# A change to a kernel

A Trainium2 kernel in raw Bass. Each change is traced through the code before it is run; then its result is given, and at the end why.

## The inputs

From the reference program:

~~~python
D_MODEL = 1024
BATCH = 1
SEQ = 256
DEPTH = 2
N_MIXERS = 2
SB_HEADS = 16
SB_HEAD_DIM = D_MODEL // SB_HEADS
SB_BLOCK = 128
RET_HEADS = 4
RET_QK_DIM = D_MODEL // RET_HEADS
RET_V_DIM = 2 * D_MODEL // RET_HEADS
RET_CHUNK = 128
ROPE_BASE = 10000.0
MLP_HIDDEN = 4 * D_MODEL
RMS_EPS = 1e-6
GN_EPS = 1e-6
N_SB_LAYERS = (DEPTH + N_MIXERS - 1) // N_MIXERS
N_RET_LAYERS = DEPTH // N_MIXERS
F32 = jnp.float32
N_A_LAYERS = DEPTH // 2
N_B_LAYERS = DEPTH - N_A_LAYERS
EPS = 1e-6
NEG_INF = -1e30
ROPE_THETA = 10000.0
GLA_HEADS = 4
GLA_DK = D_MODEL // (2 * GLA_HEADS)
GLA_DV = D_MODEL // GLA_HEADS
GLA_GATE_RANK = 16
GLA_TAU = 16.0
GLA_CHUNK = 64
GLA_IN = 2 * GLA_HEADS * GLA_DK + 2 * GLA_HEADS * GLA_DV + GLA_GATE_RANK
NSA_HEADS = 16
NSA_KV_HEADS = 4
NSA_GROUP = NSA_HEADS // NSA_KV_HEADS
NSA_HEAD_DIM = D_MODEL // NSA_HEADS
CMP_BLOCK = 32
CMP_STRIDE = 16
CMP_HIDDEN = 4 * NSA_HEAD_DIM
SEL_BLOCK = 64
SEL_TOPK = 16
WINDOW = 512
NSA_QCHUNK = 32
FFN_DIM = 2816
def setup_inputs(seed=0):
    out = dict(first_inputs(seed))
    for name, value in second_inputs(seed + 1).items():
        if name != "x":
            out[name + "_2"] = value
    return out
def setup_inputs(seed=0):
    import zlib
    import numpy as np
    out = dict(_drawn_inputs(seed))
    spreads = {}
    factors = {'norm_ffn_2': 3.129,
     'gla_norm_2': 4.837,
     'kv_norm_2': 8.0,
     'cmp_pe_k_2': 64.0,
     'cmp_pe_v_2': 64.0,
     'ffn_conv_b_2': 3.095,
     'norm_final_2': 8.678}
    for name, (base, spread) in spreads.items():
        noise = np.random.default_rng([zlib.crc32(name.encode()), seed]).standard_normal(out[name].shape)
        drawn = base * np.exp(spread * noise) if base else spread * noise
        out[name] = __import__('jax').numpy.asarray(drawn.astype(out[name].dtype))
    for name, factor in factors.items():
        out[name] = (out[name] * factor).astype(out[name].dtype)
    return out
~~~

## The kernel

This version passes the check below. Parts that the changes do not touch are left out, as marked.

~~~python
import numpy as np
import concourse.bass as bass
from concourse import mybir
F32 = mybir.dt.float32
F32R = mybir.dt.float32r
I32 = mybir.dt.int32
ALU = mybir.AluOpType
ACT = mybir.ActivationFunctionType
AX = mybir.AxisListType
T = 256
D = 1024
P = 128
TT = T // P
KT = D // P
# ... lines 15 to 21 left out
MLP_C = 4 * D // 512
FFN_TILES = 2816 // P
FFN_C = FFN_TILES // 2
CMP = 16
# ... lines 26 to 44 left out
C_CADD = C_CAUSAL + 384
# ... lines 46 to 48 left out
G_SB = 0
G_MLP = (16, 80)
# ... lines 51 to 56 left out
def build(nc, ws, small, narrow, tables, decay, rows, x_in, out):
    from contextlib import ExitStack
    ctx = ExitStack()
    with ctx:
        def sb(name, shape, dt=F32):
            return ctx.enter_context(nc.sbuf_tensor(name, shape, dt))
        def sem(name):
            return ctx.enter_context(nc.semaphore(name))
# ... lines 65 to 71 stand in the diff
        tab = sb("tab", [P, TAB])
        rowg = sb("rowg", [P, D])
        stat = sb("stat", [P, 96])
        power = sb("power", [P, 16])
        ones = sb("ones", [P, P])
        arena = sb("arena", [P, ARENA])
        ps = ctx.enter_context(nc.psum_tensor("ps", [P, 8, 512], F32))
# ... lines 79 to 83 left out
        def region(at, *dims):
            n = int(np.prod(dims))
            assert at + n <= ARENA, (at, n)
            v = arena[:, at:at + n]
            if len(dims) == 2:
                v = v.rearrange("p (a b) -> p a b", b=dims[1])
            if len(dims) == 3:
                v = v.rearrange("p (a b c) -> p a b c", b=dims[1], c=dims[2])
            return v
        xs = region(0, TT, D)
        out_junk = region(8192, TT, D)
        rt_scale, scale = region(12288, T), region(17024, T)
        narrow_raw = region(8192, N_TOTAL)
# ... lines 97 to 102 stand in the diff
        sb_left = region(9216, 2, 384)
        sb_a = [region(9984 + 768 * s, 2, 384) for s in range(2)]
        sb_at = [region(11520 + 768 * s, 2, 384) for s in range(2)]
        rt_q, rt_k = region(0, KT, T), region(2048, KT, T)
# ... lines 107 to 140 left out
        ns_q, ns_qr = region(10496, KT, T), region(12544, KT, T)
        ns_t2 = [region(14592, 2, T), region(15616, 2, T)]
        ns_gt, ns_pre = region(15104, T), region(15104, 2, T)
        ns_h = region(15616, 4, 2, 64)
        ns_kc = region(16128, NSA_KV, 2 * CMP)
        ns_hv = region(16256, 2, 2, P)
# ... lines 147 to 153 stand in the diff
        loaded, rest_loaded, narrow_in = sem("small_loaded"), sem("small_rest_loaded"), sem("narrow_loaded")
        x_loaded = [[sem(f"x_loaded{t}{c}") for c in range(2)] for t in range(TT)]
        quarter_done = sem("quarter_of_stage_done")
# ... lines 157 to 159 left out
        done = sem("piece_done")
# ... lines 161 to 164 left out
        scale_done, scale_ready = sem("token_scale_spread"), sem("token_scale_ready")
        gains_ready, ones_ready = sem("gains_ready"), sem("ones_ready")
        xT_hi, xT_lo = sem("xT_hi"), sem("xT_lo")
        h_ready = sem("h_ready")
        pow_ready = sem("power_ready")
        act_step, dve_step = sem("act_step"), sem("dve_step")
# ... lines 171 to 176 stand in the diff
        def plus(n, turn, each):
            return n if turn is None else turn * each + n
        class Hidden:
# ... lines 180 to 182 left out
            def up(self, c):
                return self.g0 + 2 * c + self.dn * max(c - self.ahead, 0)
# ... lines 185 to 195 left out
        mlp_h = [Hidden(g, MLP_C, 2, 1, 2, 1) for g in G_MLP]
# ... lines 197 to 199 left out
        SCALE_OF = {0: 0, 2: 1, 5: 2, 6: 3, 7: 4, 8: 5}
# ... lines 201 to 282 left out
        nsa_pT = sem("nsa_pT")
        nsa_pT_copied = sem("nsa_pT_copied")
# ... lines 285 to 293 stand in the diff
            def x_half(t, c):
                v = slice(c * 512, (c + 1) * 512)
                sp.dma_start(h[:, t, v], x_in[t * P:(t + 1) * P, v]).then_inc(x_loaded[t][c], 16)
            def stream(q, turn=None):
                if turn is not None or q >= RAW:
                    sp.wait_ge(lo_ready, plus(q - RAW + 1, turn, RAW))
                g, c = q // 2, (q % 2) * HALF
                src = ws[g][:, c:c + HALF] if turn is None else \
# ... lines 302 to 324 left out
        def _(pool):
# ... lines 326 to 343 left out
            for u in range(8):
                dst = rt_q if u < 4 else rt_k
# ... lines 346 to 349 left out
                gp.tensor_tensor(v[:, 1, :], b[:, 0:T], a[:, T:2 * T], ALU.add).then_inc(ret_qk, 1)
# ... lines 351 to 422 left out
        def _(pe):
            mm = nc.tensor.matmul
# ... lines 425 to 427 left out
            def turn_over(n, t, base=4, part=range(KT)):
                for k in part:
                    if n == 0 and k % 4 == 0:
                        pe.wait_ge(x_loaded[t][k // 4], 16)
                    elif n not in (0, "7b") and k % 4 == 0:
                        pe.wait_ge(h_ready, H_AT[4 if n == 5 else n] - 3 + 2 * t + k // 4)
                    if t == 1 and k % 2 == 0:
                        pe.wait_ge(xT_lo, xt_at(n, 0, k // 2))
                    r = nc.tensor.transpose(ps[:, base + k // 2, t * T + (k % 2) * P:t * T + (k % 2 + 1) * P],
                                            h[:, t, k * P:(k + 1) * P], ident)
                    if k % 2 == 1:
                        r.then_inc(xt_done, 1)
            lower, upper = range(KT // 2), range(KT // 2, KT)
            def x_tiles(n, k, t=1):
                if k % 2 == 0:
                    pe.wait_ge(xT_lo, xt_at(n, t, k // 2))
            def spread(n, b=2):
                if n == 5:
                    pe.wait_ge(fold_ready, 1)
                else:
                    pe.wait_ge(rstd_ready, 2 * n + 2)
                for t in range(TT):
                    v = (rfold if n == 5 else rstd)[:, t:t + 1].broadcast_to([P, P])
                    r = nc.tensor.transpose(ps[:, b, t * P:(t + 1) * P], v, ident)
                r.then_inc(scale_done, 1)
            def split(g, e):
                pe.wait_ge(lo_ready, 2 * g + e + 1)
            def mm3(o, lh, ll, rh, rl, start, stop):
                mm(o, lh, rh, start=start, stop=False, skip_group_check=True)
                mm(o, lh, rl, start=False, stop=False, skip_group_check=True)
                return mm(o, ll, rh, start=False, stop=stop, skip_group_check=True)
            def transposed(g, b, first=None, mid=None, src=(x_hi, x_lo)):
                s = g % RING
                for j in range(2):
                    if j == 1 and mid is not None:
                        mid()
                    for k in range(KT):
                        if j == 0 and k % 4 == 0:
                            split(g, k // 4)
                        if first is not None and j == 0:
                            x_tiles(first, k)
                        c = k * 256 + j * P
# ... lines 470 to 489 stand in the diff
                    s = (g + e) % RING
                    for t in range(TT):
                        if e == 0 and waits[t] is not None:
                            pe.wait_ge(*waits[t])
                        for k in range(4):
                            if t == 0 and k % 2 == 0:
                                split(g + e, k // 2)
                            x = 4 * e + k
                            if first is not None:
                                x_tiles(first, x, t)
# ... lines 500 to 504 left out
                        if t == 1:
                            r.then_inc(done, 1)
                        if then is not None and (e, t) in then:
                            then[e, t]()
            def add(g, tiles, t, k, first, last, src=(y_hi, y_lo)):
# ... lines 510 to 514 left out
            def accumulate(g, tiles, first, mid=None, src=(y_hi, y_lo)):
# ... lines 516 to 521 left out
                r.then_inc(done, 1)
            def close(pieces, n, waits=(None, None), src=(y_hi, y_lo)):
                for i, (g, tiles) in enumerate(pieces):
                    for k in range(2):
                        split(g, k)
                        if waits[k] is not None:
# ... lines 528 to 530 left out
                for c in range(2):
                    for i, (g, tiles) in enumerate(pieces):
                        end = i == len(pieces) - 1
                        for k in range(2):
                            at = k * D + c * 512
# ... lines 536 to 540 left out
                            if c == 1 and k == 1:
                                r.then_inc(done, 1)
                            if n is None:
                                continue
                            if len(pieces) == 1:
                                if c == 0 and k == 1:
                                    turn_over(n, 0)
                                if c == 1 and k == 0:
                                    turn_over(n, 1, part=lower)
                            elif i == 0 and k == 1:
                                if c == 0:
                                    turn_over(n, 0)
                                else:
                                    turn_over(n, 1, part=lower)
# ... lines 555 to 568 stand in the diff
                    pe.wait_ge(ready, at + 2 * c + 2)
                    if c == 0 and n in SCALE_OF:
                        pe.wait_ge(scale_ready, SCALE_OF[n] + 1)
                    pieces = [(st.down(c_) + i, st.tiles(c_)[2 * i:2 * i + 2])
                              for c_ in range(c if c < st.chunks - 1 else st.chunks - st.closing, c + 1)
                              for i in range(st.dn)]
                    if c == st.chunks - 1:
                        close(pieces, following)
                    else:
                        for i, (g, tiles) in enumerate(pieces):
                            accumulate(g, tiles, c == 0 and i == 0)
                st.run(up, down)
# ... lines 581 to 590 left out
            turn_over(0, 0, part=lower)
            for _ in range(12):
                mm(ps[:, 3, 0:P], ones[:, :], ones[:, :], start=True, stop=True, skip_group_check=True)
            def sb_first(g, banks):
                def quarter(t, q):
                    for x in (2 * q, 2 * q + 1):
                        s, k = (g + q // 2) % RING, x % 4
                        x_tiles(0, x, t)
                        r = mm3(ps[:, banks[t], :], x_hi[:, x, t * P:(t + 1) * P], x_lo[:, x, t * P:(t + 1) * P],
# ... lines 600 to 615 stand in the diff
                quarter(1, 3).then_inc(done, 1)
            def sb_z_(p):
                pe.wait_ge(sb_qk, 2 * (p // 2) + 2)
                if p >= 2:
                    pe.wait_ge(sb_out_copied, p - 1)
                for i in range(2):
                    b, o = 4 + 2 * (p % 2) + i, 64 * i
                    mm(ps[:, b, 0:P], sb_q[o:o + 64, p, 0:P], sb_k[o:o + 64, p, 0:P], start=True, stop=True,
                       skip_group_check=True)
                    r = mm(ps[:, b, P:384], sb_q[o:o + 64, p, P:T], sb_k[o:o + 64, p, :], start=False, stop=True,
                           skip_group_check=True)
# ... lines 627 to 634 left out
            def sb_av(p):
                pe.wait_ge(sb_turned_in, p + 1)
                pe.wait_ge(sb_v_in, 2 if p < 4 else 4)
                for i in range(2):
                    c, a = (2 * p + i) * 64, sb_at[p % 2][:, i, :]
                    o0, o1 = (ps[64 * i:64 * i + 64, 4 + 2 * (p % 2) + t, 384:512] for t in range(TT))
                    mm(o0, sb_v[:, 0, c:c + 64], a[:, 0:P], start=True, stop=True, skip_group_check=True)
                    mm(o1, sb_v[:, 0, c:c + 64], a[:, P:T], start=True, stop=False, skip_group_check=True)
                    r = mm(o1, sb_v[:, 1, c:c + 64], a[:, T:384], start=False, stop=True, skip_group_check=True)
                r.then_inc(sb_out, 1)
            def sb_next(p):
                if p + 1 < 6:
# ... lines 647 to 655 stand in the diff
            transposed(G_SB + 5, 1)
            sb_next(0)
            transposed(G_SB + 6, 2, mid=lambda: sb_av(0))
            sb_next(1)
            transposed(G_SB + 7, 3, mid=lambda: sb_av(1))
# ... lines 661 to 663 left out
            natural(G_SB + 8, (0, 1), ((sb_qk, 3), (sb_qk, 4)),
# ... lines 665 to 677 left out
            for t in range(TT):
                for k in range(2):
                    if t == 0:
                        split(G_SB + 14, k)
                    pe.wait_ge(sb_out_copied, 6)
                    r = add(G_SB + 14, (4, 5), t, k, False, False)
                if t == 0:
                    sb_av(6)
                    sb_turn(7)
# ... lines 687 to 693 stand in the diff
                if u >= 4:
                    pe.wait_ge(ret_freed, u - 3)
                transposed(G_RET + 2 + u, 4 + u % 4)
            def ret_score():
                for hd in range(RET_HEADS):
                    for k in range(2):
                        mm(ps[:, hd, 0:T], rt_k[:, 2 * hd + k, 0:P], rt_q[:, 2 * hd + k, :], start=k == 0, stop=k == 1)
                    for k in range(2):
                        r = mm(ps[:, hd, T:384], rt_k[:, 2 * hd + k, P:T], rt_q[:, 2 * hd + k, P:T],
# ... lines 703 to 733 left out
            accumulate(G_RET + 25, (2, 3), False, mid=lambda: ret_turn(2))
            accumulate(G_RET + 26, (4, 5), False)
            accumulate(G_RET + 27, (6, 7), False, mid=lambda: ret_turn(3))
            pe.wait_ge(ret_yT_lo, 6)
            accumulate(G_RET + 28, (0, 1), False)
# ... lines 739 to 745 stand in the diff
                    for j in range(2):
                        c = S_ALPHA + (2 * i + j) * P
                        r = mm(ps[:, (7, 4)[i], j * T:(j + 1) * T], sm[0:16, c:c + P], gl_low, start=True, stop=True,
                               skip_group_check=True)
                    r.then_inc(gla_small_proj, 1)
            def gla_level_(p, l):
# ... lines 752 to 758 left out
                elif p == 0:
                    pe.wait_ge(scale_ready, SCALE_OF[5] + 1)
                else:
                    pe.wait_ge(gla_alpha, 2)
                for i in range(2):
                    hd = 2 * p + i
                    for t in range(TT):
                        at = 2 * i + t
# ... lines 767 to 779 left out
            def gla_out(p):
# ... lines 781 to 783 left out
                for i in range(2):
                    hd = 2 * p + i
                    for t in range(TT):
# ... lines 787 to 790 left out
                        r = mm(o, gl_a[:, hd, t * P:(t + 1) * P], v[:, t, :], start=t == 0, stop=True,
                               skip_group_check=True)
# ... lines 793 to 840 left out
            pe.wait_ge(scale_ready, SCALE_OF[7] + 1)
# ... lines 842 to 847 left out
            def ns_swap(i):
# ... lines 849 to 853 left out
                mm(ps[:, b, :], swap, src, start=True, stop=True).then_inc(nsa_swapped, 1)
            def ns_first(i, e):
# ... lines 856 to 864 left out
                r.then_inc(done, 1)
# ... lines 866 to 883 left out
            def ns_cmp_qk(c):
# ... lines 885 to 888 left out
                for t in range(TT):
                    for j in range(4):
                        pr, at = 4 * c + j, j * 2 * CMP
# ... lines 892 to 900 left out
            def ns_qk(it):
                pr, br = it // 2, it % 2
# ... lines 903 to 909 left out
                pe.wait_ge(nsa_roped, pr // 2 + 1)
# ... lines 911 to 930 left out
            def ns_pv(pr):
                pe.wait_ge(nsa_pT_copied, max(2 * pr + 2, 4))
                pe.wait_ge(nsa_pT_copied2, max(2 * pr + 2, 4))
                pe.wait_ge(nsa_cmp_pT_copied, pr // 4 + 1)
                if pr:
                    pe.wait_ge(nsa_oT_lo, pr)
# ... lines 937 to 949 left out
            def ns_fill():
# ... lines 951 to 959 left out
                if n % 4 == 3:
                    r.then_inc(done, 1)
# ... lines 962 to 1017 left out
        def _(act):
# ... lines 1019 to 1025 left out
            def sumsq(n):
                for t in range(TT):
                    if n > 0:
                        act.wait_ge(h_ready, H_AT[n] - (2 if n != 5 else 1) * (1 - t))
                    A(xs[:, t, :], h[:, t, :], ACT.Square, accum_out=ssq[:, t:t + 1]).then_inc(ss_ready, 1)
            def hi_half(q):
                c = (q % 2) * HALF
                act.wait_ge(weights_in[q % RAW], 16 * (q // RAW + 1))
                A(w_hi[:, q // 2 % RING, c:c + HALF], ring[:, q % RAW, :], ACT.Copy).then_inc(hi_ready, 1)
            def hi(g):
                hi_half(2 * g)
                hi_half(2 * g + 1)
            def refill(g):
                if g + RING < G_END:
                    act.wait_ge(done, g + 1)
# ... lines 1041 to 1044 left out
            def tiles(n, t, dst=x_hi, base=4, part=range(4)):
                for b in part:
                    act.wait_ge(xt_done, xt_at(n, t, b))
                    for k in (2 * b, 2 * b + 1):
                        r = A(dst[:, k, t * P:(t + 1) * P], ps[:, base + b, t * T + (k % 2) * P:t * T + (k % 2 + 1) * P],
                              ACT.Copy, scale=gain(n, k))
                    r.then_inc(xT_hi, 1)
            def norm(n, *late):
                tiles(n, 0)
                tiles(n, 1)
                for g in late[:-1]:
                    refill(g)
                sumsq(4 if n == 5 else n)
# ... lines 1058 to 1069 stand in the diff
                        act.wait_ge(narrow_in, 16)
# ... lines 1071 to 1084 stand in the diff
                    if c < st.chunks - st.closing:
                        for i in range(st.dn):
# ... lines 1087 to 1093 stand in the diff
                def par(u, j):
                    c = S_CONV + n * FFN_TILES * 8 + 8 * u + j
                    return sm[:, c:c + 1]
                def product_hi(u):
                    act.wait_ge(pr, at + u + 1)
# ... lines 1099 to 1105 stand in the diff
                        r.then_inc(base, 1)
                        if u:
                            product_hi(u - 1)
                        refill(st.up(c) + u % 2)
                        act.wait_ge(conv_done, at + u + 1)
                        A(silu[:, u % 2, :], conv[:, u % 2, 0, :], ACT.Silu).then_inc(sl, 1)
                    if u == units - 1:
                        product_hi(u)
                def down(c):
                    if c < st.chunks - st.closing:
# ... lines 1116 to 1120 left out
            tiles(0, 0, part=(0, 1))
            hi_half(0)
            hi_half(1)
            tiles(0, 1, part=(0, 1))
            tiles(0, 0, part=(2, 3))
            hi_half(2)
            tiles(0, 1, part=(2, 3))
            hi_half(3)
# ... lines 1129 to 1136 stand in the diff
            act.wait_ge(rstd_ready, 2)
            for t in range(TT):
                evac(t, G_SB + 1, sb_v[:, t, 0:512], sb_v_in, scale=rstd[:, t:t + 1])
            act.wait_ge(scale_done, 1)
            A(scale, ps[:, 4, 0:T], ACT.Copy).then_inc(scale_ready, 1)
            for g in range(1, 4):
                refill(G_SB + g)
            def pair_banks(p):
                return ps[:, 4 + 2 * (p % 2):6 + 2 * (p % 2), 0:384]
            def sb_sigmoids(p):
                act.wait_ge(sb_z, p + 1)
                A(sb_keep[p % 2], pair_banks(p), ACT.Sigmoid, scale=-1.0).then_inc(sb_kept, 1)
                A(sb_sig[p % 2], pair_banks(p), ACT.Sigmoid).then_inc(sb_taken, 1)
            def sb_copy(p):
                act.wait_ge(sb_turned, p + 1)
                A(sb_at[p % 2], pair_banks(p), ACT.Copy).then_inc(sb_turned_in, 1)
            def sb_hi(p):
                act.wait_ge(sb_out, p + 1)
                A(y_hi[:, p, :].rearrange("p (t q) -> p t q", q=P), ps[:, 4 + 2 * (p % 2):6 + 2 * (p % 2), 384:512],
                  ACT.Copy).then_inc(sb_out_hi, 1)
# ... lines 1157 to 1191 left out
            def ret_scale(hd):
                act.wait_ge(ret_rstd, hd + 1)
                for t in range(TT):
                    v = rt_g[:, t, hd * 512:(hd + 1) * 512]
                    A(v, v, ACT.Copy, scale=rs8[:, 2 * hd + t:2 * hd + t + 1]).then_inc(ret_y, 1)
            def ret_turned(hd):
                for j in range(2):
                    g = 2 * hd + j
                    act.wait_ge(ret_transposed, g + 1)
                    if g >= 4:
                        act.wait_ge(done, G_RET + 24 + g - 4 + 1)
# ... lines 1203 to 1244 left out
            A(gl_x[:, :, :], gl_x[:, :, :], ACT.Exp, scale=-1.0 / 16.0).then_inc(gla_decay, 1)
# ... lines 1246 to 1255 left out
            def gla_across_(p):
                act.wait_ge(gla_level[p], 9)
                A(gl_across[:, 2 * p:2 * p + 2, :], ps[:, gl_bank[p][0], 0:T].rearrange("p (a t) -> p a t", t=P),
                  ACT.Copy).then_inc(gla_across_in, 1)
# ... lines 1260 to 1305 left out
            def ns_inner_(i):
                act.wait_ge(done, G_NSA + 9 + 2 * i)
                A(ns_pre[0:60, i, :], ps[0:60, 2 + i, 0:256], ACT.Copy).then_inc(nsa_inner_hidden, 1)
            def ns_gelu_square():
                for i in range(2):
                    act.wait_ge(nsa_hidden, i + 1)
                    x = ps[:, 2 + i, 256:384].rearrange("p (c n) -> p c n", n=64)[:, :, 0:60]
                    A(ns_h[:, i, :, 0:60], x, ACT.Square).then_inc(nsa_square, 1)
            def ns_gelu_tanh():
                for i in range(2):
                    act.wait_ge(nsa_inner, i + 1)
                    A(ns_h[:, i, :, 0:60], ns_h[:, i, :, 0:60], ACT.Tanh, scale=0.7978845608028654).then_inc(nsa_tanh, 1)
# ... lines 1318 to 1327 left out
            def ns_cmp_copy(c):
                act.wait_ge(nsa_cmp_pT, c + 1)
                A(ns_cp[:, 2 * c:2 * c + 2, :], ns_cmp_at, ACT.Copy).then_inc(nsa_cmp_pT_copied, 1)
# ... lines 1331 to 1338 left out
            def ns_copy(it):
# ... lines 1340 to 1342 left out
                A(ns_p[it % 4][:, 0, :], ps[:, 6, 0:384], ACT.Copy).then_inc(nsa_pT_copied, 1)
            def ns_hi(pr):
                act.wait_ge(nsa_o, pr + 1)
                A(x_hi[:, pr, :].rearrange("p (t n) -> p t n", n=P), ns_o, ACT.Copy).then_inc(nsa_oT_hi, 1)
# ... lines 1347 to 1360 left out
            for i in range(2):
                act.wait_ge(nsa_blocks_f32, i + 1)
                A(ns_xh[:, i, :, :], ns_x[:, i, :, :], ACT.Copy).then_inc(nsa_blocks_hi, 1)
# ... lines 1364 to 1370 left out
            A(ns_gate[:, :, :], ps[:, 1, T:T + 128].rearrange("p (t n) -> p t n", n=64)[:, :, 0:48],
              ACT.Copy).then_inc(nsa_gate_in, 1)
# ... lines 1373 to 1411 left out
            def out_square(t, c):
                act.wait_ge(h_ready, H_AT[9] - 3 + 2 * t + c)
                v = slice(c * 512, (c + 1) * 512)
                A(out_junk[:, t, v], h[:, t, v], ACT.Square, accum_out=ss8[:, 2 * t + c:2 * t + c + 1]).then_inc(ss_ready, 1)
            def out_scale(t):
# ... lines 1417 to 1419 left out
                A(v, v, ACT.Copy, scale=rstd[:, t:t + 1]).then_inc(xs_ready[0], 1)
# ... lines 1421 to 1427 left out
        def _(dve):
# ... lines 1429 to 1434 left out
            def mean_square(n, t):
                dve.wait_ge(ss_ready, 2 * n + t + 1)
                V.tensor_scalar(msq[:, t:t + 1], ssq[:, t:t + 1], 1.0 / D, EPS, ALU.mult, ALU.add).then_inc(ms_ready, 1)
# ... lines 1438 to 1442 left out
            def lo(g):
                lo_half(2 * g)
                lo_half(2 * g + 1)
# ... lines 1446 to 1477 left out
            def scaled(dst, src, sc, by=1.0):
                return V.scalar_tensor_tensor(dst, src.rearrange("p (a t) -> p a t", t=T), by,
                                              sc.unsqueeze(1).broadcast_to([P, 2, T]), ALU.mult, ALU.mult)
            def y_pair(i, b, ready):
                V.tensor_tensor(y_lo[:, i:i + 2, :], ps[:, b, :].rearrange("p (a t) -> p a t", t=T),
                                y_hi[:, i:i + 2, :].bitcast(F32), ALU.subtract).then_inc(ready, 1)
            def natural_norm(n, row, dst, ready):
                dve.wait_ge(row_in, 16 * (row + 1))
                dve.wait_ge(rstd_ready, 2 * n)
                for t in range(TT):
# ... lines 1488 to 1490 left out
                    V.scalar_tensor_tensor(dst[:, t, :], h[:, t, :], rstd[:, t:t + 1], rowg[:, :],
                                           ALU.mult, ALU.mult).then_inc(ready, 1)
            def residual_part(n, g, t, c):
                if t == 0 or c == 0:
                    dve.wait_ge(quarter_done, 2 * residuals[0] - 1 + t)
                else:
                    dve.wait_ge(done, g + 1)
# ... lines 1498 to 1503 left out
            def residual(n, g, following, early=False):
# ... lines 1505 to 1511 left out
                    residual_part(n, g, 1, 0)
                tiles(following, 1, part=(0, 1))
# ... lines 1514 to 1520 stand in the diff
                        dve.wait_ge(rest_loaded, 16)
# ... lines 1522 to 1532 stand in the diff
                        refill(st.up(c) + u % 2)
                def down(c):
                    if c < st.chunks - st.closing:
                        for i in range(st.dn):
# ... lines 1537 to 1543 stand in the diff
                def par(u, j):
                    c = S_CONV + n * FFN_TILES * 8 + 8 * u + j
                    return sm[:, c:c + 1]
# ... lines 1547 to 1551 left out
                def product(u):
                    dve.wait_ge(sl, at + u + 1)
                    V.tensor_tensor(prod[:, u % 2, :], silu[:, u % 2, :], conv[:, u % 2, 1, :], ALU.mult).then_inc(pr, 1)
                def product_lo(u):
                    dve.wait_ge(pr, at + u + 1)
                    dve.wait_ge(hh, at + u + 1)
                    i = st.tiles(u // 2)[u % 2]
                    V.tensor_tensor(y_lo[:, i, :], prod[:, u % 2, :], y_hi[:, i, :].bitcast(F32), ALU.subtract)\
                     .then_inc(ready, 1)
# ... lines 1561 to 1574 stand in the diff
                            V.scalar_tensor_tensor(v, conv_in[:, u % 2, e, 0:T - 1], par(u, 2 + e), v,
                                                   ALU.mult, ALU.add).then_inc(tap, 1)
                        dve.wait_ge(tap, 2 * (at + u) + 2)
                        for e in range(2):
                            v = conv[:, u % 2, e, 2:T]
                            r = V.scalar_tensor_tensor(v, conv_in[:, u % 2, e, 0:T - 2], par(u, e), v,
                                                       ALU.mult, ALU.add)
                        r.then_inc(conv_done, 1)
                    if u == units - 1:
                        product(u)
                        product_lo(u)
# ... lines 1586 to 1588 left out
                dve.wait_ge(scale_ready, SCALE_OF[6 if n == 0 else 8] + 1)
# ... lines 1590 to 1593 left out
            V.tensor_tensor(v, v, sm[:, S_GAIN + (GAINS - 1) * KT:S_GAIN + GAINS * KT], ALU.mult).then_inc(gains_ready, 1)
# ... lines 1595 to 1597 left out
            tiles(0, 0, part=(0, 1))
            lo_half(0)
            lo_half(1)
            tiles(0, 1, part=(0, 1))
            tiles(0, 0, part=(2, 3))
# ... lines 1603 to 1610 stand in the diff
                dve.wait_ge(done, G_SB + g + 1)
                u = j // 2
                scaled((sb_k if j % 2 else sb_q)[:, 2 * u:2 * u + 2, :], ps[:, b, :], scale, 1.0 if j % 2 else 0.125)\
                    .then_inc(sb_qk, 1)
            dead = tab[:, C_DEAD:C_DEAD + 384][:, ::-1].unsqueeze(1).broadcast_to([P, 2, 384])
# ... lines 1616 to 1627 left out
            def out_copy(p):
                dve.wait_ge(sb_out_hi, p + 1)
                V.tensor_tensor(y_lo[:, p, :].rearrange("p (t q) -> p t q", q=P),
                                ps[:, 4 + 2 * (p % 2):6 + 2 * (p % 2), 384:512],
                                y_hi[:, p, :].bitcast(F32).rearrange("p (t q) -> p t q", q=P),
# ... lines 1633 to 1642 stand in the diff
            sb_unit(2)
            refill(G_SB + 4)
            sb_unit(3)
            for p in range(6):
# ... lines 1647 to 1649 left out
                refill(G_SB + 5 + p)
# ... lines 1651 to 1667 left out
            dve.wait_ge(scale_ready, SCALE_OF[2] + 1)
# ... lines 1669 to 1672 left out
            for u in range(8):
                dve.wait_ge(done, G_RET + 2 + u + 1)
# ... lines 1675 to 1728 left out
            dve.wait_ge(scale_ready, SCALE_OF[5] + 1)
            dve.wait_ge(gla_small_proj, 1)
            V.tensor_tensor(gl_low, ps[0:16, 4, 0:T], scale[0:16, :], ALU.mult).then_inc(gla_low_in, 1)
            def gla_unit(u):
                dve.wait_ge(done, G_GLA + 2 + u + 1)
# ... lines 1734 to 1753 left out
            def gla_copy(p, l):
# ... lines 1755 to 1758 left out
                dst, src = gl_a[:, 2 * p:2 * p + 2, :].rearrange("p a (t n) -> p (a t) n", n=P), ps[:, gl_bank[p][l % 2], :]
                if l == 0:
                    m, src = m.unsqueeze(1).broadcast_to([P, 4, P]), src.rearrange("p (a n) -> p a n", n=P)
                else:
# ... lines 1763 to 1765 left out
                    dst = dst.rearrange("p a (b c m) -> p a b c m", c=2, m=h_)[:, :, :, 1, :]
                    src = src[:, 0:T].rearrange("p (a b m) -> p a b m", b=64 // h_, m=h_)
                V.copy_predicated(dst, m, src).then_inc(gla_copied[p], 1)
# ... lines 1769 to 1839 left out
            dve.wait_ge(scale_ready, SCALE_OF[7] + 1)
            def ns_unit(u):
                dve.wait_ge(done, G_NSA + 2 + u + 1)
                scaled(ns_kvs[:, u, :, :] if u < 2 else ns_k[:, u - 2, :, :], ps[:, 4 + u, :], scale).then_inc(nsa_kv, 1)
            def ns_queries(u):
                dve.wait_ge(done, G_NSA + (7 if u == 0 else 11 + u))
                scaled(ns_q[:, 2 * u:2 * u + 2, :], ps[:, u % 2, :], scale, 0.125).then_inc(nsa_q_in, 1)
# ... lines 1847 to 1853 left out
            def ns_rope(u):
# ... lines 1855 to 1858 left out
                V.tensor_tensor(v, v, ns_t2[0], ALU.add).then_inc(nsa_roped, 1)
# ... lines 1860 to 1866 left out
            def ns_gelu():
# ... lines 1868 to 1877 left out
                for g in range(2):
                    for c in range(2):
                        src = ns_h[:, 3, c, :].rearrange("p (a n) -> p a n", n=CMP)[:, 2 * g:2 * g + 2, :]
                        dst = ns_hv[:, g, c, :].rearrange("p (a b n) -> p a b n", b=4, n=CMP)
                        r = V.tensor_copy(dst, src.unsqueeze(2).broadcast_to([P, 2, 4, CMP]))
                r.then_inc(nsa_gelu, 1)
            def ns_cmp_values():
                dve.wait_ge(nsa_cmp_kv, 2)
                dve.wait_ge(nsa_kd, 2)
                for g in range(2):
                    V.tensor_tensor(ns_vbd[:, g, :, :],
                                    ps[:, 3, 384 + g * 64:384 + (g + 1) * 64].unsqueeze(1).broadcast_to([P, 8, 64]),
                                    tab[:, C_BD:C_BD + 8].unsqueeze(2).broadcast_to([P, 8, 64]), ALU.mult).then_inc(nsa_vbd, 1)
# ... lines 1891 to 1893 left out
            def ns_cmp_scores(c):
                s, m, _ = ns_cmp(c)
                dve.wait_ge(nsa_cmp_scores, c + 1)
                add = tab[:, C_CADD:C_CADD + TT * CMP].rearrange("p (t n) -> p t n", n=CMP)
                V.tensor_tensor(s, ns_cmp_at.rearrange("p t (h n) -> p t h n", n=CMP),
                                add.unsqueeze(2).broadcast_to([P, TT, 8, CMP]), ALU.add).then_inc(nsa_cmp_scores_copied, 1)
                dve.wait_ge(nsa_cmp_scores_copied, c + 1)
                link(V.tensor_reduce(m, s, AX.X, ALU.max))
                V.tensor_tensor(s, s, m.unsqueeze(3).broadcast_to([P, TT, 8, CMP]), ALU.subtract).then_inc(nsa_cmp_shifted, 1)
            def ns_cmp_p(c):
# ... lines 1904 to 1910 left out
                V.tensor_tensor(s, s, l.unsqueeze(3).broadcast_to([P, TT, 8, CMP]), ALU.mult).then_inc(nsa_cmp_p, 1)
# ... lines 1912 to 1924 left out
            def ns_coef(it):
# ... lines 1926 to 1930 left out
                pr, br = it // 2, it % 2
# ... lines 1932 to 1935 left out
            def ns_lo(pr):
                dve.wait_ge(nsa_oT_hi, pr + 1)
# ... lines 1938 to 1970 left out
            V.tensor_tensor(ns_gt[0:48, :], ps[0:48, 1, 0:T], scale[0:48, :], ALU.mult).then_inc(nsa_gate_scaled, 1)
# ... lines 1972 to 2033 left out
            def out_mean_square(t, c):
# ... lines 2035 to 2038 left out
                else:
                    V.scalar_tensor_tensor(m, s, 1.0 / D, m, ALU.mult, ALU.add).then_inc(ms_ready, 1)
# ... lines 2041 to 2067 left out
    for at in (0, T):
# ... lines 2069 to 2100 left out
def kernel(**inputs):
# ... lines 2102 to 2112 left out
    def hidden(up, down, chunks, dn, ahead):
        for c in range(chunks + ahead):
            if c < chunks:
                for ix in up(c):
                    cols(*ix)
            if c >= ahead:
                for i in range(dn):
                    rows_(down, 256 * (dn * (c - ahead) + i))
    def mlp(n):
# ... lines 2122 to 2128 left out
    def mixer(w, n_cols, n_both, out, first=0):
# ... lines 2130 to 2205 left out
~~~

## The check

Each version is built for the chip and then run in the instruction-level simulator with its race detector on. The run must end, and the outputs must be finite and agree with the reference within bounds. A version can fail by a data race, a semaphore race, a deadlock, NaN or inf, wrong values, a read of memory that it has not written, or a refusal by the build. The simulator fills memory that was never written with NaN and refuses most reads of bytes that still belong to an earlier tile.

## Change 1, to the kernel above

~~~diff
--- before.py
+++ after.py
@@ -65,7 +65,8 @@
         ring = sb("ring", [P, RAW, HALF])
         w_hi, w_lo = sb("w_hi", [P, RING, PIECE], F32R), sb("w_lo", [P, RING, PIECE], F32R)
         h = sb("h", [P, TT, D])
-        x_hi, x_lo = sb("x_hi", [P, KT, T], F32R), sb("x_lo", [P, KT, T], F32R)
+        x_both = sb("x_both", [P, KT, 2, T], F32R)
+        x_hi, x_lo = x_both[:, :, 0, :], x_both[:, :, 1, :]
         y_hi, y_lo = sb("y_hi", [P, KT, T], F32R), sb("y_lo", [P, KT, T], F32R)
         n_hi, n_lo = sb("n_hi", [P, N_TOTAL], F32R), sb("n_lo", [P, N_TOTAL], F32R)
         sm = sb("sm", [P, S_TOTAL])
@@ -97,6 +98,7 @@
         relu, square = region(2048, 2, 512), region(5120, 2, 512)
         conv, conv_in = region(3072, 2, 2, T), region(6144, 2, 2, T)
         silu, prod = region(4096, 2, T), region(4608, 2, T)
+        conv_small = region(2048, 2, 2, T)
         sb_q, sb_k, sb_v = region(0, KT, T), region(2048, KT, T), region(4096, TT, D)
         sb_keep = [region(6144 + 768 * s, 2, 384) for s in range(2)]
         sb_sig = [region(7680 + 768 * s, 2, 384) for s in range(2)]
@@ -147,7 +149,8 @@
         ns_gate = region(16768, TT, 48)
         ns_m, ns_l, ns_f = (region(16864 + 8 * j, 2, 2, 2) for j in range(3))
         ns_cm, ns_cl = region(16896, TT, 16), region(16928, TT, 16)
-        ns_xhf, ns_xlf = (x[:, :, :].rearrange("p a t -> p (a t)") for x in (x_hi, x_lo))
+        ns_xf = x_both[:, :, :, :].rearrange("p a b t -> p (a b t)")
+        ns_xhf, ns_xlf = ns_xf[:, 0:KT * T], ns_xf[:, KT * T:2 * KT * T]
         ns_xh, ns_xl = (x[:, 0:1920].rearrange("p (i l n) -> p i l n", i=2, n=60) for x in (ns_xhf, ns_xlf))
         ns_cmp_at = ps[:, 4:6, 384:512]
         ns_o = ps[:, 6:8, 384:512]
@@ -171,6 +174,8 @@
         stored = sem("stored")
         def bank(u):
             return u if u < 2 else 4 + u % 4
+        def pair_bank(u):
+            return 2 * u if u < 2 else 4 + 2 * (u % 2)
         def xt_at(n, t, b):
             at = ((1, 2, 5, 6), (3, 4, 7, 8))[t][b] if n == 0 else 4 * t + b + 1
             return 8 * XT_OF[n] + at
@@ -285,9 +290,9 @@
         nsa_o = sem("nsa_o")
         nsa_oT_hi = sem("nsa_oT_hi")
         nsa_oT_lo = sem("nsa_oT_lo")
-        mlp_s = [(sem(f"mlp{i}_freed"), sem(f"mlp{i}_hidden"), sem(f"mlp{i}_hi"), sem(f"mlp{i}_square")) for i in range(2)]
+        mlp_s = (sem("mlp_freed"), sem("mlp_hidden"), sem("mlp_hi"), sem("mlp_square"), sem("mlp_small"))
         ffn_s = (sem("ffn_freed"), sem("ffn_hidden"), sem("ffn_base"), sem("ffn_tap"), sem("ffn_conv"),
-                 sem("ffn_silu"), sem("ffn_product"), sem("ffn_hi"))
+                 sem("ffn_silu"), sem("ffn_product"), sem("ffn_hi"), sem("ffn_small"), sem("ffn_scaled"))
         block = ctx.enter_context(nc.Block())
         @block.sync
         def _(sp):
@@ -470,20 +475,23 @@
                         r = mm3(ps[:, b, j * T:(j + 1) * T], w_hi[:, s, c:c + P], w_lo[:, s, c:c + P],
                                 src[0][:, k, :], src[1][:, k, :], k == 0, k == KT - 1)
                 r.then_inc(done, 1)
-            def first_unit(g, b, n):
+            def wide(g, b, first=None, mid=None):
                 s = g % RING
-                for e in range(2):
-                    for j in range(2):
-                        if j == 0:
-                            split(g, e)
-                        for k in (lower, upper)[e]:
-                            if j == 0:
-                                x_tiles(n, k)
-                            c = k * 256 + j * P
-                            r = mm3(ps[:, b, j * T:(j + 1) * T], w_hi[:, s, c:c + P], w_lo[:, s, c:c + P],
-                                    x_hi[:, k, :], x_lo[:, k, :], (j, k) == (0, 0), k == KT - 1)
-                        if (e, j) == (0, 0):
-                            turn_over(n, 1, part=upper)
+                for part, j in [(e, j) for e in range(2) for j in range(2)] if first is not None else [(None, 0), (None, 1)]:
+                    if j == 1 and mid is not None:
+                        mid()
+                    for k in range(KT) if part is None else (lower, upper)[part]:
+                        if j == 0 and k % 4 == 0:
+                            split(g, k // 4)
+                        if j == 0 and first is not None:
+                            x_tiles(first, k)
+                        c = k * 256 + j * P
+                        mm(ps[:, b + j, :], w_hi[:, s, c:c + P], x_both[:, k, :, :], start=k == 0, stop=False,
+                           skip_group_check=True)
+                        r = mm(ps[:, b + j, T:2 * T], w_lo[:, s, c:c + P], x_hi[:, k, :], start=False, stop=k == KT - 1,
+                               skip_group_check=True)
+                    if (part, j) == (0, 0):
+                        turn_over(first, 1, part=upper)
                 r.then_inc(done, 1)
             def natural(g, banks, waits=(None, None), first=None, then=None):
                 for e in range(2):
@@ -555,14 +563,10 @@
             def hidden(n, st, freed, ready, following, at=0):
                 def up(c):
                     for u in (2 * c, 2 * c + 1):
-                        if u >= 6:
-                            pe.wait_ge(freed, at + u - 3)
-                        if u == 0:
-                            first_unit(st.up(c), bank(u), n)
-                        else:
-                            transposed(st.up(c) + u % 2, bank(u))
-                        if u == 0 and n in SCALE_OF:
-                            spread(n)
+                        if u >= 4:
+                            pe.wait_ge(freed, at + u - 1)
+                        wide(st.up(c) + u % 2, pair_bank(u), first=n if u == 0 else None,
+                             mid=(lambda: spread(n, 6)) if u == 1 and n in SCALE_OF else None)
                 def down(c):
                     if st.chunks - st.closing <= c < st.chunks - 1:
                         return
@@ -600,16 +604,17 @@
                                 w_hi[:, s, k * 512:(k + 1) * 512], w_lo[:, s, k * 512:(k + 1) * 512],
                                 x == 0, x == KT - 1)
                     return r
-                for q in range(2):
-                    split(g, q)
-                    quarter(0, q)
+                split(g, 0)
+                quarter(0, 0)
                 turn_over(0, 1, part=lower)
+                split(g, 1)
+                quarter(0, 1)
                 turn_over(0, 0, part=upper)
                 quarter(1, 0)
                 quarter(1, 1).then_inc(done, 1)
+                turn_over(0, 1, part=upper)
                 split(g + 1, 0)
                 quarter(0, 2)
-                turn_over(0, 1, part=upper)
                 quarter(1, 2)
                 split(g + 1, 1)
                 quarter(0, 3)
@@ -647,9 +652,8 @@
                     sb_z_(p + 1)
                 sb_turn(p)
             sb_first(G_SB, (0, 1))
-            spread(0, 4)
             transposed(G_SB + 2, 2)
-            transposed(G_SB + 3, 3)
+            transposed(G_SB + 3, 3, mid=lambda: spread(0, 4))
             pe.wait_ge(sb_v_in, 1)
             transposed(G_SB + 4, 0, mid=lambda: sb_z_(0))
             pe.wait_ge(sb_v_in, 2)
@@ -687,7 +691,7 @@
             r.then_inc(done, 1)
             sb_av(7)
             close([(G_SB + 15, (6, 7))], 1, ((sb_out_copied, 7), (sb_out_copied, 8)))
-            hidden(1, mlp_h[0], mlp_s[0][0], mlp_s[0][1], 2)
+            hidden(1, mlp_h[0], mlp_s[0], mlp_s[1], 2)
             natural(G_RET, (0, 1), first=2)
             spread(2)
             for u in range(8):
@@ -739,7 +743,7 @@
             accumulate(G_RET + 29, (2, 3), False)
             pe.wait_ge(ret_yT_lo, 8)
             close([(G_RET + 30, (4, 5)), (G_RET + 31, (6, 7))], 3)
-            hidden(3, mlp_h[1], mlp_s[1][0], mlp_s[1][1], 5)
+            hidden(3, mlp_h[1], mlp_s[0], mlp_s[1], 5, 2 * MLP_C)
             def gla_logits():
                 pe.wait_ge(gla_low_in, 1)
                 for i in range(2):
@@ -1058,12 +1062,13 @@
                 refill(late[-1])
             def spread(n, dst):
                 act.wait_ge(scale_done, SCALE_OF[n] + 1)
-                A(dst, ps[:, 2, 0:T], ACT.Copy).then_inc(scale_ready, 1)
+                A(dst, ps[:, 6 if n in (6, 8) else 2, 0:T], ACT.Copy).then_inc(scale_ready, 1)
             def evac(b, g, dst, freed, func=ACT.Copy, scale=1.0):
                 act.wait_ge(done, g + 1)
                 A(dst, ps[:, b, :], func, scale=scale).then_inc(freed, 1)
             def mlp(n):
-                freed, ready, hh, sq = mlp_s[n]
+                freed, ready, hh, sq, low = mlp_s
+                at = n * 2 * MLP_C
                 st = mlp_h[n]
                 def up(c):
                     if (n, c) == (0, 4):
@@ -1071,14 +1076,15 @@
                         act.wait_ge(rest_loaded, 16)
                         A(n_hi[:, :], narrow_raw, ACT.Copy).then_inc(n_ready, 1)
                     for u in (2 * c, 2 * c + 1):
-                        g = st.up(c) + u % 2
+                        g, b = st.up(c) + u % 2, pair_bank(u)
                         act.wait_ge(done, g + 1)
                         if u >= 2:
-                            act.wait_ge(ready, u - 1)
-                        A(relu[:, u % 2, :], ps[:, bank(u), :], ACT.Relu).then_inc(freed, 1)
-                        act.wait_ge(freed, u + 1)
+                            act.wait_ge(sq, at + u - 1)
+                        A(relu[:, u % 2, :].rearrange("p (a t) -> p a t", t=T), ps[:, b:b + 2, T:2 * T], ACT.Copy)\
+                            .then_inc(low, 1)
+                        act.wait_ge(sq, at + u + 1)
                         i = st.tiles(c)[2 * (u % 2)]
-                        A(y_hi[:, i:i + 2, :], relu[:, u % 2, :].rearrange("p (a t) -> p a t", t=T), ACT.Square)\
+                        A(y_hi[:, i:i + 2, :], square[:, u % 2, :].rearrange("p (a t) -> p a t", t=T), ACT.Copy)\
                             .then_inc(hh, 1)
                         refill(g)
                 def down(c):
@@ -1087,7 +1093,7 @@
                             refill(st.down(c) + i)
                 st.run(up, down)
             def ffn(n):
-                freed, ready, base, tap, conv_done, sl, pr, hh = ffn_s
+                freed, ready, base, tap, conv_done, sl, pr, hh, low, scaled_in = ffn_s
                 at = n * FFN_TILES
                 st = ffn_h[n]
                 units = 2 * st.chunks
@@ -1099,7 +1105,12 @@
                     A(y_hi[:, st.tiles(u // 2)[u % 2], :], prod[:, u % 2, :], ACT.Copy).then_inc(hh, 1)
                 def up(c):
                     for u in (2 * c, 2 * c + 1):
-                        act.wait_ge(freed, at + u + 1)
+                        act.wait_ge(done, st.up(c) + u % 2 + 1)
+                        if u >= 2:
+                            act.wait_ge(freed, at + u - 1)
+                        b = pair_bank(u)
+                        A(conv_small[:, u % 2, :, :], ps[:, b:b + 2, T:2 * T], ACT.Copy).then_inc(low, 1)
+                        act.wait_ge(scaled_in, at + u + 1)
                         for e in range(2):
                             r = A(conv[:, u % 2, e, :], conv_in[:, u % 2, e, :], ACT.Identity,
                                   scale=par(u, 4 + e), bias=par(u, 6 + e))
@@ -1129,8 +1140,8 @@
             for t in range(TT):
                 for c in range(2):
                     act.wait_ge(x_loaded[t][c], 16)
+            hi(2)
             sumsq(0)
-            hi(2)
             act.dma_start(tab[:, 0:384], tables[0][:, 0:384]).then_inc(tab_in, 16)
             hi(3)
             refill(G_SB)
@@ -1514,7 +1525,8 @@
                 residual_part(n, g, 1, 1)
                 tiles(following, 1, part=(2, 3))
             def mlp(n):
-                freed, ready, hh, sq = mlp_s[n]
+                freed, ready, hh, sq, low = mlp_s
+                at = n * 2 * MLP_C
                 st = mlp_h[n]
                 def up(c):
                     if (n, c) == (0, 4):
@@ -1522,11 +1534,14 @@
                         dve.wait_ge(n_ready, 1)
                         V.tensor_tensor(n_lo[:, :], narrow_raw, n_hi[:, :].bitcast(F32), ALU.subtract).then_inc(n_ready, 1)
                     for u in (2 * c, 2 * c + 1):
-                        dve.wait_ge(freed, u + 1)
-                        v = relu[:, u % 2, :]
-                        V.tensor_tensor(square[:, u % 2, :], v, v, ALU.mult).then_inc(sq, 1)
-                        dve.wait_ge(sq, u + 1)
-                        dve.wait_ge(hh, u + 1)
+                        dve.wait_ge(low, at + u + 1)
+                        v, b = relu[:, u % 2, :], pair_bank(u)
+                        o = v.rearrange("p (a t) -> p a t", t=T)
+                        V.tensor_tensor(o, ps[:, b:b + 2, 0:T], o, ALU.add).then_inc(freed, 1)
+                        dve.wait_ge(freed, at + u + 1)
+                        V.scalar_tensor_tensor(square[:, u % 2, :], v, 0.0, v, ALU.max, ALU.mult).then_inc(sq, 1)
+                        dve.wait_ge(sq, at + u + 1)
+                        dve.wait_ge(hh, at + u + 1)
                         i = st.tiles(c)[2 * (u % 2)]
                         V.tensor_tensor(y_lo[:, i:i + 2, :], square[:, u % 2, :].rearrange("p (a t) -> p a t", t=T),
                                         y_hi[:, i:i + 2, :].bitcast(F32), ALU.subtract).then_inc(ready, 1)
@@ -1537,7 +1552,7 @@
                             refill(st.down(c) + i)
                 st.run(up, down)
             def ffn(n):
-                freed, ready, base, tap, conv_done, sl, pr, hh = ffn_s
+                freed, ready, base, tap, conv_done, sl, pr, hh, low, scaled_in = ffn_s
                 at = n * FFN_TILES
                 st = ffn_h[n]
                 units = 2 * st.chunks
@@ -1561,14 +1576,17 @@
                 def up(c):
                     for u in (2 * c, 2 * c + 1):
                         g = st.up(c) + u % 2
-                        dve.wait_ge(done, g + 1)
-                        scaled(conv_in[:, u % 2, :, :], ps[:, bank(u), :], scale).then_inc(freed, 1)
+                        dve.wait_ge(low, at + u + 1)
+                        b, v = pair_bank(u), conv_in[:, u % 2, :, :]
+                        V.tensor_tensor(v, ps[:, b:b + 2, 0:T], conv_small[:, u % 2, :, :], ALU.add).then_inc(freed, 1)
+                        dve.wait_ge(freed, at + u + 1)
+                        V.tensor_tensor(v, v, scale.unsqueeze(1).broadcast_to([P, 2, T]), ALU.mult).then_inc(scaled_in, 1)
                         if u:
                             product(u - 1)
                         refill_behind(g)
                         if u:
                             product_lo(u - 1)
-                        dve.wait_ge(freed, at + u + 1)
+                        dve.wait_ge(scaled_in, at + u + 1)
                         dve.wait_ge(base, at + u + 1)
                         for e in range(2):
                             v = conv[:, u % 2, e, 1:T]
@@ -1603,8 +1621,8 @@
             lo_half(2)
             tiles(0, 1, part=(2, 3))
             lo_half(3)
+            lo(2)
             fold(0)
-            lo(2)
             lo(3)
             def sb_unit(j):
                 g, b = ((2, 2), (3, 3), (4, 0), (5, 1), (6, 2), (7, 3), (10, 2), (11, 4))[j]
@@ -1633,10 +1651,10 @@
                                 ALU.subtract).then_inc(sb_out_copied, 1)
             refill(G_SB)
             dve.wait_ge(scale_ready, SCALE_OF[0] + 1)
+            sb_unit(0)
             refill(G_SB + 1)
-            sb_unit(0)
+            sb_unit(1)
             refill(G_SB + 2)
-            sb_unit(1)
             refill(G_SB + 3)
             dve.wait_ge(tab_in, 16)
             sb_weigh(0)
~~~

### Trace

Step 1. Hunks in order.
- x_hi/x_lo become interleaved views of one x_both [P, 8, 2, 256].
- conv_small is added at arena 2048..3071.
- ns_xhf/ns_xlf become the first and last 2048 words of x_both.
- pair_bank is added: u=0→0, 1→2, even→4, odd→6.
- mlp_s becomes one shared set with "small"; ffn_s gains small and scaled.
- first_unit is replaced by wide: two banks per unit, two matmuls per k.
- PE hidden: freed wait from u=4, spread into bank 6 in the middle of u=1.
- sb_first is reordered; spread(0,4) moves into piece 3; hidden calls get shared semaphores and `2 * MLP_C`.
- ACT: spread reads bank 6 for n 6 and 8; mlp and ffn copy the small halves; hi(2) moves before sumsq.
- DVE: adds the halves, squares, scales; lo(2) and the first sb_units move.

Step 2. wide arithmetic. Matmul 1 sends x_both[:, k, :, :], 512 columns, into bank b+j: columns 0..255 get w_hi·x_hi, 256..511 get w_hi·x_lo. Matmul 2 adds w_lo·x_hi to 256..511. The sum of halves equals mm3's three terms. Output is exactly 2 KiB, one bank. `start=k == 0` occurs once per bank, covers every column, and no other group shares the bank. With first given, the order is (0,0),(0,1),(1,0),(1,1); each bank still starts at its own k=0. The moving operand is [P,2,256] against a [P,512] output; counts agree, partitions come from dim 0. Whether the builder compares ranks is not visible.

Step 3. Do the early units tread on residual banks 0..3? wide u=0 writes bank 0 first, as before. Bank 1 starts only after `turn_over(first, 1, part=upper)`, whose h_ready wait is for H_AT[n]-3+2+1 = H_AT[n], all four residual parts. u=1 on 2,3 is later still. u=2 on 4,5 and u=3 on 6,7 need the turned tiles read: u=0 waits xT_lo for all k of t=1, and turn_over for t=1 waited for t=0. That side is ordered.

Step 4. Reuse of pairs. u=4 (4,5) waits freed >= at+3, three units freed, u=2 included. u=5 needs u=3: at+4. u=15 needs u=13: at+14. Freed is incremented by DVE's add, which waited low, so ACT's read is covered too. down(0) accumulates after ready >= at+2, later than freed for u=0 and 1. Second mlp: at=16 on PE, ACT and DVE; MLP_C=8 gives 16 increments per layer.

Step 5. MLP buffers. ACT writes relu[u%2] at u after sq >= at+u-1, so u-2 was squared. DVE adds in place, waits freed, writes square, waits sq and hh, subtracts. square at u: ACT read u-2 before hh(u-2), on which DVE waited. First trips: low 1, freed 1, sq 1, hh 1, ready 1; no cycle. max(v,0)·v is relu squared. y_hi overwriting keeps `act.wait_ge(done, g + 1)`.

Step 6. FFN buffers. conv_small 2048..3071 ends where conv begins at 3072; silu is 4096, prod 4608, conv_in 6144. Reuse at u waits freed >= at+u-1, DVE's read at u-2. First write follows done of piece g0, after PE waited h_ready, so older DVE work there is behind. DVE: one PSUM input and one SBUF input, legal. ACT's conv write waits scaled_in(u), issued after product(u-2) on DVE, so conv's old reader is past. Last unit 21 brings low, freed and scaled_in to at+22.

Step 7. Spread in bank 6, n=6 and 8. At the middle of u=1, bank 6's tiles have been read (step 3). Next writer of bank 6 is u=3, which has no freed wait and no scale_ready wait; the printed `scale_ready` wait on PE sits in down(0). Can u=3 overwrite the row before `A(dst, ps[:, 6 ...])`? PE needs split(g0+3), so the question becomes whether lo of that piece follows the copy. Four pieces are primed (0..3) and refill uses g+RING, consistent with a ring of 4; g0+3 is then filled by refill of g0-1.

Step 8. On DVE the ffn waits `scale_ready, SCALE_OF[...] + 1` before its units, and unit 0 calls `refill_behind(g)`, not refill(g). Its body is left out. Its name and its use before product_lo suggest it serves the previous piece; then lo(g0+3) comes after the scale wait and u=3 is ordered behind ACT's read. If instead g0-1 were refilled earlier, this would be a race on bank 6. Printed lines do not establish the failure; this stays the chief risk. u=4 and later are ordered through freed.

Step 9. sb_first. Turn order remains (0,lower),(1,lower),(0,upper),(1,upper), matching xt_at 1,2 / 3,4 / 5,6 / 7,8. quarter(0,1) uses k=2,3 of the piece, after split(g,1). turn_over(0,1,upper) waits xT_lo 5 and 6, which DVE gives without needing piece 1. No cycle.

Step 10. spread(0,4) in piece 3. Bank 4's tiles were read. ACT copies it; sb_z_(0) writes bank 4 after sb_qk >= 2, and DVE's sb_units follow scale_ready. DVE before the scale wait needs lo(3) and refill(G_SB), done 1. PE reaches the spread with lo(3) present. sb_unit(1) needs done 4, which needs only the spread's rstd_ready. PE's piece 4 was refilled before that. It runs.

Step 11. Moved hi(2)/lo(2): both precede sumsq and fold on their engines; neither depends on them. hi(2) feeds lo(2). No wait turns round.

Step 12. NSA aliases. ns_xh now covers hi and lo of k 0..3, ns_xl of k 4..7. Any conflict with x tiles goes through PE, which reads hi and lo together; matmuls complete in order, so a wait good for x_hi reads also serves x_lo. The exact waits for the "7b" refill are left out. ns_hi and ns_lo later write x_hi[:, pr] and x_lo[:, pr], after the blocks' matmuls, by the nsa_o wait.

Step 13. Weighing. No certain fault appears. The riskiest access is u=3's write of bank 6 after the spread; the chain DVE scale_ready wait, `refill_behind(g)`, `split` most likely closes it. A race there is the leading alternative, then a shape check on the 3-D moving operand. The forecast is a pass.

Verdict before the run: it passes the check (chance of passing: 74 in 100).

### Result

The version failed with a data race.

~~~text
PsumBankConflict: PSUM bank conflict (core 0): PE WRITE(ps) and the earlier Activation READ(ps) both use PSUM bank 6, partitions 0-31, and nothing orders them: the earlier instruction is Activation instruction #548 and engine PE is only synchronized with Activation instructions through #546.
Prior Instruction I-9739 : ACT Activation wait:S[token_scale_spread]>=4 out=[dt.float32@arena_set+17024:[[17408, 128], [1, 256]]] in=[dt.float32@ps_set+3072:[[4096, 128], [1, 256]], 0, 1, 0] func=ActivationFunctionType.Copy  update:S[token_scale_ready]++1
Current Instruction I-5253 :  PE Matmult wait:S[piece_lo]>=263 out=[dt.float32@ps_set+3072:[[4096, 128], [1, 512]]] in=[dt.float32r@x_both_set:[[4096, 128], [1, 512]], dt.float32r@w_hi_set+6144:[[8192, 128], [1, 128]]] start_tensor_calc=True stop_tensor_calc=False tile_size=(128, 128) tile_position=(0, 0) 
~~~

## Trying a fix

Steps 7 and 8: Activation #548, waiting `token_scale_spread` >= 4, is layer 6's copy of bank 6; `piece_lo` >= 263 marks piece 131, unit u=3. `refill_behind` did not close it. Unit 3 needs `scale_ready` on PE, for layer 8 too; the wait in `down(0)` is too late.

~~~diff
--- before.py
+++ after.py
@@ -566,4 +566,6 @@
                         if u >= 4:
                             pe.wait_ge(freed, at + u - 1)
+                        if u == 3 and n in SCALE_OF:
+                            pe.wait_ge(scale_ready, SCALE_OF[n] + 1)
                         wide(st.up(c) + u % 2, pair_bank(u), first=n if u == 0 else None,
                              mid=(lambda: spread(n, 6)) if u == 1 and n in SCALE_OF else None)
~~~

The wait orders the write of unit 3 after the copy in layers 6 and 8. No cycle appears: the copy needs the spread inside unit 1, and DVE already requires `scale_ready` before the `freed` increments on which unit 4 waits. The remaining risk is a later fault hidden by this one, chiefly in the NSA part, where the interleaved `x_both` aliases rest on left-out waits. That lowers the chance moderately. Chance of passing: 83 in 100.

The patched version passed the check.

The run confirms that waiting for the copy's own increment before unit 3 closes the conflict; the patched version was not run on a chip. This cures the fault and keeps the whole change. It gives up overlap between that copy and unit 3 in both FFN layers. The later `scale_ready` wait in `down(0)` is now redundant on PE, so moving it up would serve as well.

## Why change 1 failed

The deciding rule, in the message and the Trainium skill's PSUM page, is that accesses by two engines to one bank and quadrant must be ordered. Before the change, the scales lay in bank 2, which `bank(u)` never returns, and `down(0)` waited for `scale_ready` before the accumulation. On a chip an overlap raises an error and corrupts the read; whether it would overlap there is not run.

The trace in hindsight. Step 7 found the exact pair: unit 3 has neither a `freed` nor a `scale_ready` wait. Step 8 then closed it from a name: `refill_behind(g)`, whose "name and its use before product_lo suggest it serves the previous piece". Step 13 called the chain "most likely" closed while forecasting a pass.

The printed code did not support that. ACT's `norm` ends in `refill(late[-1])` with no dependence on the scale copy. Which pieces the FFN's call passes is not printed, but nothing printed keeps the split of piece g0+3 behind the copy. The message shows the guess of step 8 false: the matmul waited for `piece_lo` >= 263, and PE was still synchronized with Activation only through #546. `split` proves that weights are split, not that ACT has read PSUM. With no printed line ordering the two, the conflict should have been the forecast.

The other counts hold: `freed` at u=4 and 15, 16 increments per MLP layer, 22 FFN units. No second fault showed: the patched version passed.

To carry over. When a change moves a short-lived PSUM value into another bank, find the next access to that bank and quadrant by an engine other than the reader, and show that it comes after the read: by a wait on the reader's own increment, or by a chain of waits that passes behind it. A weight-ready wait does not serve unless its chain is shown to pass behind the read.
